# Order of the three split-precision products (high and low parts of weights and activations) in the general linear, value-projection and split down-projection matmul loops

A Trainium2 kernel in raw Bass, reviewed for correctness before it was run.

## The reference

~~~python
import math
import jax, jax.numpy as jnp
from jax import lax
import numpy as np
D_MODEL = 1024
BATCH = 1
SEQ = 256
DEPTH = 2
GRID_W = 64
CTX_LEN = 256
N_MIXERS = 4
Q_BLOCK = 128
CHUNK = 64
ROPE_THETA = 10000.0
NORM_EPS = 1e-6
N_MOD = 9
D_FF = 2816
DIFF_HEADS = 8
DIFF_HEAD_DIM = D_MODEL // DIFF_HEADS // 2
RET_HEADS = 4
RET_KEY_DIM = D_MODEL // RET_HEADS
RET_VAL_DIM = 2 * D_MODEL // RET_HEADS
HGRN_EXPAND = 128
HGRN_HEADS = D_MODEL // HGRN_EXPAND
HGRN_KEY_DIM = HGRN_EXPAND
HGRN_VAL_DIM = D_MODEL // HGRN_HEADS
GQA_HEAD_DIM = 128
GQA_Q_HEADS = D_MODEL // GQA_HEAD_DIM
GQA_KV_HEADS = 2
GQA_GROUP = GQA_Q_HEADS // GQA_KV_HEADS
kernel_name = "hybrid_interleaved_diffusion_trunk"
def _rms(x, eps=NORM_EPS):
    xf = x.astype(jnp.float32)
    return (xf * lax.rsqrt(jnp.mean(xf * xf, axis=-1, keepdims=True) + eps)).astype(x.dtype)
def _modulate(h, shift, scale):
    return _rms(h) * (1.0 + scale) + shift
def _split_mod(v):
    v = v.reshape(*v.shape[:-1], N_MOD, 1, D_MODEL)
    return [v[..., k, :, :] for k in range(N_MOD)]
def _swiglu(h, w13, w2):
    a, b = jnp.split(h @ w13, 2, axis=-1)
    return (jax.nn.silu(a) * b) @ w2
def _axial_rope_tables(n_tokens, head_dim):
    rows = n_tokens // GRID_W
    row = jnp.repeat(jnp.arange(rows, dtype=jnp.float32), GRID_W)
    col = jnp.tile(jnp.arange(GRID_W, dtype=jnp.float32), rows)
    nq = head_dim // 4
    inv = ROPE_THETA ** (-jnp.arange(nq, dtype=jnp.float32) * 2.0 / (head_dim // 2))
    ang = jnp.stack([row[:, None] * inv, col[:, None] * inv], axis=1)
    return jnp.cos(ang), jnp.sin(ang)
def _apply_rope(x, cos, sin):
    shp = x.shape
    xr = x.reshape(*shp[:-1], 2, 2, shp[-1] // 4)
    x1, x2 = xr[..., 0, :], xr[..., 1, :]
    extra = len(shp) - 3
    c = cos.reshape(cos.shape[0], *([1] * extra), 2, -1)
    s = sin.reshape(sin.shape[0], *([1] * extra), 2, -1)
    out = jnp.stack([x1 * c - x2 * s, x2 * c + x1 * s], axis=-2)
    return out.reshape(shp).astype(x.dtype)
def _to_blocks(t):
    B, T = t.shape[:2]
    return jnp.moveaxis(t.reshape(B, T // Q_BLOCK, Q_BLOCK, *t.shape[2:]), 1, 0)
def _from_blocks(t):
    nb, B, qb = t.shape[:3]
    return jnp.moveaxis(t, 0, 1).reshape(B, nb * qb, *t.shape[3:])
def _chunk_gla(q, k, v, log_a, s0):
    B, T, H, _ = q.shape
    n = T // CHUNK
    def chunks(t):
        return jnp.moveaxis(t.astype(jnp.float32).reshape(B, n, CHUNK, *t.shape[2:]), 1, 0)
    causal = jnp.tril(jnp.ones((CHUNK, CHUNK), dtype=bool))
    def step(state, inp):
        qc, kc, vc, lc = inp
        b = jnp.cumsum(lc, axis=1)
        b_last = b[:, -1]
        q_dec = qc * jnp.exp(b)
        k_dec = kc * jnp.exp(-b)
        att = jnp.where(causal, jnp.einsum('bchk,bshk->bhcs', q_dec, k_dec), 0.0)
        o = (jnp.einsum('bchk,bhkv->bchv', q_dec, state)
             + jnp.einsum('bhcs,bshv->bchv', att, vc))
        state = (jnp.exp(b_last)[..., None] * state
                 + jnp.einsum('bshk,bshv->bhkv', kc * jnp.exp(b_last[:, None] - b), vc))
        return state, o
    state, o = lax.scan(step, s0, (chunks(q), chunks(k), chunks(v), chunks(log_a)))
    o = jnp.moveaxis(o, 0, 1).reshape(B, T, H, v.shape[-1]).astype(v.dtype)
    return o, state
def _bidir_scan(q_c, v_c, dirs_c, q_l, v_l, dirs_l):
    B, _, H, dk = q_c.shape
    s0 = jnp.zeros((B, H, dk, v_c.shape[-1]), jnp.float32)
    rev = lambda t: t[:, ::-1]
    (kcf, lcf), (kcb, lcb) = dirs_c
    (klf, llf), (klb, llb) = dirs_l
    oc_f, s_f = _chunk_gla(q_c, kcf, v_c, lcf, s0)
    oc_b, s_b = _chunk_gla(rev(q_c), rev(kcb), rev(v_c), rev(lcb), s0)
    ol_f, _ = _chunk_gla(q_l, klf, v_l, llf, s_f)
    ol_b, _ = _chunk_gla(rev(q_l), rev(klb), rev(v_l), rev(llb), s_b)
    return oc_f + rev(oc_b), ol_f + rev(ol_b)
def _diff_attention(h_lat, h_ctx, w_in, w_out, lam, subln_g, layer_idx, need_ctx):
    H, d = DIFF_HEADS, DIFF_HEAD_DIM
    lam_init = 0.8 - 0.6 * math.exp(-0.3 * layer_idx)
    l32 = lam.astype(jnp.float32)
    lam_full = jnp.exp(jnp.sum(l32[0] * l32[1])) - jnp.exp(jnp.sum(l32[2] * l32[3])) + lam_init
    cos, sin = _axial_rope_tables(h_lat.shape[1], d)
    def project(h, rotate):
        B, T, _ = h.shape
        q, k, v = jnp.split(h @ w_in, 3, axis=-1)
        q = q.reshape(B, T, H, 2, d) * (d ** -0.5)
        k = k.reshape(B, T, H, 2, d)
        if rotate:
            q, k = _apply_rope(q, cos, sin), _apply_rope(k, cos, sin)
        return q, k, v.reshape(B, T, H, 2 * d)
    def attend(q, k, v):
        s = jnp.einsum('bqhjd,bshjd->bhjqs', q, k).astype(jnp.float32)
        p = jax.nn.softmax(s, axis=-1)
        a = (p[:, :, 0] - lam_full * p[:, :, 1]).astype(v.dtype)
        o = jnp.einsum('bhqs,bshe->bqhe', a, v)
        return _rms(o) * subln_g * (1.0 - lam_init)
    def out_proj(o):
        B, T = o.shape[:2]
        return o.reshape(B, T, D_MODEL) @ w_out
    ql, kl, vl = project(h_lat, True)
    qc, kc, vc = project(h_ctx, False)
    k_all = jnp.concatenate([kc, kl], axis=1)
    v_all = jnp.concatenate([vc, vl], axis=1)
    o_lat = _from_blocks(lax.map(lambda qb: attend(qb, k_all, v_all), _to_blocks(ql)))
    o_ctx = out_proj(attend(qc, kc, vc)) if need_ctx else None
    return out_proj(o_lat), o_ctx
def _retention(h_lat, h_ctx, w_in, w_out, decay_exp, need_ctx):
    H, dk, dv = RET_HEADS, RET_KEY_DIM, RET_VAL_DIM
    D = D_MODEL
    log_gamma = jnp.log1p(-jnp.exp2(-decay_exp.astype(jnp.float32)))
    cos, sin = _axial_rope_tables(h_lat.shape[1], dk)
    def project(h, rotate):
        B, T, _ = h.shape
        q, k, v, g = jnp.split(h @ w_in, [D, 2 * D, 4 * D], axis=-1)
        q = q.reshape(B, T, H, dk)
        k = k.reshape(B, T, H, dk) * (dk ** -0.5)
        if rotate:
            q, k = _apply_rope(q, cos, sin), _apply_rope(k, cos, sin)
        dirs = tuple((k, jnp.broadcast_to(log_gamma[r][None, None, :, None], (B, T, H, 1)))
                     for r in range(2))
        return q, v.reshape(B, T, H, dv), dirs, g
    ql, vl, dl, gl = project(h_lat, True)
    qc, vc, dc, gc = project(h_ctx, False)
    o_ctx, o_lat = _bidir_scan(qc, vc, dc, ql, vl, dl)
    def readout(o, g):
        B, T = o.shape[:2]
        return (jax.nn.silu(g) * _rms(o).reshape(B, T, 2 * D)) @ w_out
    return readout(o_lat, gl), (readout(o_ctx, gc) if need_ctx else None)
def _hgrn2(h_lat, h_ctx, w_in, w_out, lb_logits, norm_g, layer_idx, need_ctx):
    H, dk, dv = HGRN_HEADS, HGRN_KEY_DIM, HGRN_VAL_DIM
    p = jax.nn.softmax(lb_logits.astype(jnp.float32), axis=0)
    lb = (jnp.cumsum(p, axis=0) - p[0])[layer_idx].reshape(H, dk)
    def project(h):
        B, T, _ = h.shape
        q, i, g, zf, zb = jnp.split(h @ w_in, 5, axis=-1)
        q = jax.nn.silu(q).reshape(B, T, H, dk)
        def gate(z):
            f = lb + (1.0 - lb) * jax.nn.sigmoid(z.astype(jnp.float32).reshape(B, T, H, dk))
            return (1.0 - f, jnp.log(f))
        return q, i.reshape(B, T, H, dv), (gate(zf), gate(zb)), g
    ql, il, dl, gl = project(h_lat)
    qc, ic, dc, gc = project(h_ctx)
    o_ctx, o_lat = _bidir_scan(qc, ic, dc, ql, il, dl)
    def readout(o, g):
        B, T = o.shape[:2]
        return ((_rms(o) * norm_g).reshape(B, T, D_MODEL) * jax.nn.silu(g)) @ w_out
    return readout(o_lat, gl), (readout(o_ctx, gc) if need_ctx else None)
def _gqa(h_lat, h_ctx, w_in, w_out, q_g, k_g, need_ctx):
    Hk, G, d = GQA_KV_HEADS, GQA_GROUP, GQA_HEAD_DIM
    cos, sin = _axial_rope_tables(h_lat.shape[1], d)
    def project(h, rotate):
        B, T, _ = h.shape
        q, k, v = jnp.split(h @ w_in, [D_MODEL, D_MODEL + Hk * d], axis=-1)
        q = _rms(q.reshape(B, T, Hk, G, d)) * q_g * (d ** -0.5)
        k = _rms(k.reshape(B, T, Hk, d)) * k_g
        if rotate:
            q, k = _apply_rope(q, cos, sin), _apply_rope(k, cos, sin)
        return q, k, v.reshape(B, T, Hk, d)
    def attend(q, k, v):
        s = jnp.einsum('bqhgd,bshd->bhgqs', q, k).astype(jnp.float32)
        pr = jax.nn.softmax(s, axis=-1).astype(v.dtype)
        return jnp.einsum('bhgqs,bshd->bqhgd', pr, v)
    def out_proj(o):
        B, T = o.shape[:2]
        return o.reshape(B, T, D_MODEL) @ w_out
    ql, kl, vl = project(h_lat, True)
    qc, kc, vc = project(h_ctx, False)
    k_all = jnp.concatenate([kc, kl], axis=1)
    v_all = jnp.concatenate([vc, vl], axis=1)
    o_lat = _from_blocks(lax.map(lambda qb: attend(qb, k_all, v_all), _to_blocks(ql)))
    o_ctx = out_proj(attend(qc, kc, vc)) if need_ctx else None
    return out_proj(o_lat), o_ctx
def setup_inputs(seed: int = 0) -> dict:
    key = jax.random.key(seed)
    ks = jax.random.split(key, 32)
    D, F = D_MODEL, D_FF
    cnt = [len(range(m, DEPTH, N_MIXERS)) for m in range(N_MIXERS)]
    nA, nB, nC, nD = cnt
    def nrm(i, shape, scale):
        return jax.random.normal(ks[i], shape, jnp.float32) * scale
    gqa_in = D + 2 * GQA_KV_HEADS * GQA_HEAD_DIM
    return {
        "x": nrm(0, (BATCH, SEQ, D), 1.0),
        "c": nrm(1, (BATCH, D), 1.0),
        "ctx": nrm(2, (BATCH, CTX_LEN, D), 1.0),
        "c_ctx": nrm(3, (D,), 1.0),
        "mod_w": nrm(4, (DEPTH, D, N_MOD * D), 0.5 * D ** -0.5),
        "mod_b": nrm(5, (DEPTH, N_MOD * D), 0.02),
        "ffn1_w13": nrm(6, (DEPTH, D, 2 * F), D ** -0.5),
        "ffn1_w2": nrm(7, (DEPTH, F, D), F ** -0.5),
        "ffn2_w13": nrm(8, (DEPTH, D, 2 * F), D ** -0.5),
        "ffn2_w2": nrm(9, (DEPTH, F, D), F ** -0.5),
        "diff_w_in": nrm(10, (nA, D, 3 * D), D ** -0.5),
        "diff_w_out": nrm(11, (nA, D, D), D ** -0.5),
        "diff_lambda": nrm(12, (nA, 4, DIFF_HEAD_DIM), 0.1),
        "diff_subln_g": 1.0 + nrm(13, (nA, 2 * DIFF_HEAD_DIM), 0.02),
        "ret_w_in": nrm(14, (nB, D, 6 * D), D ** -0.5),
        "ret_w_out": nrm(15, (nB, 2 * D, D), (2 * D) ** -0.5),
        "ret_decay_exp": 5.0 + jnp.arange(RET_HEADS, dtype=jnp.float32) + nrm(16, (nB, 2, RET_HEADS), 0.1),
        "hgrn_w_in": nrm(17, (nC, D, 5 * D), D ** -0.5),
        "hgrn_w_out": nrm(18, (nC, D, D), D ** -0.5),
        "hgrn_lb_logits": nrm(19, (DEPTH, D), 0.1),
        "hgrn_norm_g": 1.0 + nrm(20, (nC, HGRN_VAL_DIM), 0.02),
        "gqa_w_in": nrm(21, (nD, D, gqa_in), D ** -0.5),
        "gqa_w_out": nrm(22, (nD, D, D), D ** -0.5),
        "gqa_q_norm_g": 1.0 + nrm(23, (nD, GQA_HEAD_DIM), 0.02),
        "gqa_k_norm_g": 1.0 + nrm(24, (nD, GQA_HEAD_DIM), 0.02),
        "final_norm_g": 1.0 + nrm(25, (D,), 0.02),
    }
def reference(x, c, ctx, c_ctx, mod_w, mod_b, ffn1_w13, ffn1_w2, ffn2_w13, ffn2_w2,
              diff_w_in, diff_w_out, diff_lambda, diff_subln_g,
              ret_w_in, ret_w_out, ret_decay_exp,
              hgrn_w_in, hgrn_w_out, hgrn_lb_logits, hgrn_norm_g,
              gqa_w_in, gqa_w_out, gqa_q_norm_g, gqa_k_norm_g,
              final_norm_g):
    cond_lat = jax.nn.silu(c)
    cond_ctx = jax.nn.silu(c_ctx)
    h, hc = x, ctx
    for i in range(DEPTH):
        kind, j = i % N_MIXERS, i // N_MIXERS
        need_ctx = i < DEPTH - 1
        ml = _split_mod(cond_lat @ mod_w[i] + mod_b[i])
        mc = _split_mod(cond_ctx @ mod_w[i] + mod_b[i])
        h = h + 0.5 * ml[2] * _swiglu(_modulate(h, ml[0], ml[1]), ffn1_w13[i], ffn1_w2[i])
        hc = hc + 0.5 * mc[2] * _swiglu(_modulate(hc, mc[0], mc[1]), ffn1_w13[i], ffn1_w2[i])
        a_l = _modulate(h, ml[3], ml[4])
        a_c = _modulate(hc, mc[3], mc[4])
        if kind == 0:
            o_l, o_c = _diff_attention(a_l, a_c, diff_w_in[j], diff_w_out[j], diff_lambda[j],
                                       diff_subln_g[j], i, need_ctx)
        elif kind == 1:
            o_l, o_c = _retention(a_l, a_c, ret_w_in[j], ret_w_out[j], ret_decay_exp[j], need_ctx)
        elif kind == 2:
            o_l, o_c = _hgrn2(a_l, a_c, hgrn_w_in[j], hgrn_w_out[j], hgrn_lb_logits,
                              hgrn_norm_g[j], i, need_ctx)
        else:
            o_l, o_c = _gqa(a_l, a_c, gqa_w_in[j], gqa_w_out[j], gqa_q_norm_g[j],
                            gqa_k_norm_g[j], need_ctx)
        h = h + ml[5] * o_l
        h = h + 0.5 * ml[8] * _swiglu(_modulate(h, ml[6], ml[7]), ffn2_w13[i], ffn2_w2[i])
        if need_ctx:
            hc = hc + mc[5] * o_c
            hc = hc + 0.5 * mc[8] * _swiglu(_modulate(hc, mc[6], mc[7]), ffn2_w13[i], ffn2_w2[i])
    return _rms(h) * final_norm_g
_drawn_inputs = setup_inputs
def setup_inputs(seed=0):
    import zlib
    import numpy as np
    out = dict(_drawn_inputs(seed))
    spreads = {}
    factors = {'diff_lambda': 3.766, 'diff_subln_g': 8.0, 'final_norm_g': 2.808}
    for name, (base, spread) in spreads.items():
        noise = np.random.default_rng([zlib.crc32(name.encode()), seed]).standard_normal(out[name].shape)
        drawn = base * np.exp(spread * noise) if base else spread * noise
        out[name] = __import__('jax').numpy.asarray(drawn.astype(out[name].dtype))
    for name, factor in factors.items():
        out[name] = (out[name] * factor).astype(out[name].dtype)
    return out
~~~

## The kernel before

This version passed the check below.

Parts that the change does not touch are left out, as marked.

~~~python
from contextlib import ExitStack
import concourse.bass as bass
from concourse import mybir
import numpy as np
ALU = mybir.AluOpType
ACT = mybir.ActivationFunctionType
AX = mybir.AxisListType
F32 = mybir.dt.float32
F32R = mybir.dt.float32r
P = 128
D = 1024
DT = D // P
LAT = 256
CTX = 256
TOK = LAT + CTX
TT = TOK // P
F = 2816
FT = F // P
DEPTH = 2
N_MOD = 9
MODT = N_MOD * DT
EPS = 1e-6
POOLED = 6
GRID_W = 64
THETA = 10000.0
CW = 256
W2_ROWS = (6, 5, 6, 5)
UP_PAIRS = F // CW
DH = 8
DD = 64
LAM_INIT = 0.8 - 0.6 * float(np.exp(np.float64(0.0)))
V = 4 * DH
TURN_LAG = 4
AT_SQUARE, AT_HI = TURN_LAG + 5, TURN_LAG + 10
AT_MEAN, AT_SCALE, AT_LO = TURN_LAG + 6, TURN_LAG + 7, TURN_LAG + 10
AT_TURN = TURN_LAG + 10
V_STEPS = 4 * (DH - 1) + AT_HI + 1
RH = 4
RK = 256
RV = 512
UNITS = DEPTH * MODT // 2
START_UNITS = 2 * DT // 2
START_ROW_SHIFTS = ()
START_ROWS = [(part, d) for d in range(DT) for part in ("scale", "shift") if part == "scale" or d in START_ROW_SHIFTS]
START_MADE = [("shift", d) for d in range(DT) if d not in START_ROW_SHIFTS]
UNIT_STEPS = 4
PIECE = DT * CW // 2
UP_UNITS = 2 * UP_PAIRS - 1
G_STEPS = 18
# ... lines 50 to 66 left out
def shape_constants():
# ... lines 68 to 70 left out
    parts = [np.eye(P, dtype=np.float32), swap_rows(DD // 4), gap,
             np.tile(dcos, (2, 1)), np.tile(dsin, (2, 1)), rcos[:P], rcos[P:], rsin[:P], rsin[P:]]
    return np.ascontiguousarray(np.concatenate(parts, axis=1))
COLUMNS = DEPTH * MODT + DT + 1 + 2 * DT
C_KEEP = 2 * P + LAT
C_DROPE = C_KEEP
C_RROPE = C_DROPE + 2 * LAT
C_ALL = C_RROPE + 4 * LAT
def plan():
    phases = []
    at = dict(q=0, sa=0, sb=0, n=0, x=0, u=0, xh=0, nm=0, st=0, sq=0, fold=0, half=0, xp=0, unit=START_UNITS, fa=0)
    def add(kind, q=0, s=0, sa=0, sb=0, n=0, x=0, u=0, **kw):
        phases.append(dict(kind=kind, **at, **kw))
# ... lines 84 to 86 left out
        if kind == "norm":
            parts = kw["T"] // LAT
            made = (dict(x=DT, xh=2 * DT, nm=DT, st=1, sq=DT) if at["n"] == 0 else
                    dict(xp=parts * DT // 2, xh=parts * DT, nm=parts * DT, st=parts, sq=POOLED + 2 * parts, fold=3 * parts - 2,
                         half=parts - 1))
        for key, v in dict(dict(q=q, sa=s + sa, sb=s + sb, n=n, x=x, u=u), **made).items():
# ... lines 93 to 131 left out
def trunk(nc, tokens, columns, cond_rows, row_params, mod_start, mod_rows, f1_w13, f1_w2, f2_w13, f2_w2,
# ... lines 133 to 137 left out
    with ExitStack() as stack:
        def sb(name, shape, dt=F32, where=stack):
            return where.enter_context(nc.sbuf_tensor(name, shape, dt))
        def sem(name):
            return stack.enter_context(nc.semaphore(name))
        hT = sb("hT", [P, DT, TOK])
        xh = sb("xh", [P, DT, TOK], F32R)
        xl = sb("xl", [P, DT, TOK], F32R)
        raw = sb("raw", [P, 4, PIECE])
        cond_row = raw[:, 2:4, :]
        wh = sb("wh", [P, 2, 8, CW], F32R)
        wl = sb("wl", [P, 2, 8, CW], F32R)
        tmp = sb("tmp", [P, 5, TOK])
        keep = sb("keep", [P, C_KEEP])
# ... lines 152 to 227 left out
        pt = stack.enter_context(nc.psum_tensor("pt", [P, 8, TOK], F32))
        SUM, BC = 7, 6
# ... lines 230 to 467 left out
        def _(act):
# ... lines 469 to 471 left out
            def split(pair, s, rows=DT, late=False, pieces=(0, 1)):
                act.wait_ge(chunk_done, 2 * pair + s - 1)
                for p in pieces:
                    part_rows, k0 = halves_of(rows)[p], p * halves_of(rows)[0]
                    slot = raw_slot(late, s, p)
                    act.wait_ge(raw_landed[slot], 16 * raw_count(late, pair, s))
                    nc.scalar.copy(flat(wh[:, s, k0:k0 + part_rows]), raw[:, slot, 0:part_rows * CW]).then_inc(hi_ready, 1)
            def tile_done(set_use, s, t, n):
                if t == 0:
# ... lines 481 to 524 left out
            def start_pieces(p):
                for s in range(2):
                    cut = slice(p * DT // 2, (p + 1) * DT // 2)
                    act.wait_ge(start_piece_landed[2 * p + s], 16)
                    nc.scalar.copy(flat(wh[:, s, cut]), modw_slot[:, s] if p else raw[:, s, :]).then_inc(hi_ready, 1)
            act.wait_ge(cols_landed, 16)
            nc.scalar.activation(cond[:].rearrange("p k j -> p (k j)"), cond_in, ACT.Silu).then_inc(cond_ready, 1)
# ... lines 532 to 537 left out
            for n_ph, ph in enumerate(phases):
                kind, q0, s0, T = ph["kind"], ph["q"], (ph["sa"], ph["sb"]), ph.get("T")
                late = is_late(ph)
                if kind == "norm":
                    n, m0 = ph["n"], ph["L"] * MODT + 3 * ph["sub"] * DT
                    if n == 0:
                        for k in range(DT):
# ... lines 545 to 547 left out
                            for b in range(2):
                                cut = slice(b * LAT, (b + 1) * LAT)
                                nc.scalar.activation(xh[:, k, cut], start_sq[k][:, cut], ACT.Identity, bias=modT[:, k, b:b + 1],
                                                     scale=sc1[:, k, b:b + 1]).then_inc(x_hi_done, 1)
                            if k >= 4:
# ... lines 553 to 565 left out
                    def half_tile(half, k):
                        cut = slice(half * LAT, (half + 1) * LAT)
                        act.wait_ge(normed, ph["nm"] + half * DT + k + 1)
                        nc.scalar.activation(xh[:, k, cut], tmp[:, k % 4, cut], ACT.Identity,
                                             bias=modT[:, m0 + k, half:half + 1]).then_inc(x_hi_done, 1)
                    if T == TOK:
# ... lines 572 to 668 left out
                elif kind == "diff_attn":
# ... lines 670 to 684 left out
                    def hi_o(h):
                        act.wait_ge(o_turned, h + 1)
                        nc.scalar.activation(xh[:, h, :], pt[:, SUM, :], ACT.Copy, scale=subg).then_inc(o_hi, 1)
                    for v in range(V_STEPS):
                        if TURN_LAG <= v < V + TURN_LAG:
# ... lines 690 to 726 left out
        def _(dve):
# ... lines 728 to 730 left out
            def rest(chunk, s, rows=DT, late=False, pieces=(0, 1)):
                for p in pieces:
                    part_rows, k0 = halves_of(rows)[p], p * halves_of(rows)[0]
                    cut = slice(k0, k0 + part_rows)
                    dve.wait_ge(hi_ready, 2 * chunk + p + 1)
                    nc.vector.tensor_tensor(flat(wl[:, s, cut]), raw[:, raw_slot(late, s, p), 0:part_rows * CW],
                                            flat(wh[:, s, cut].bitcast(F32)), ALU.subtract).then_inc(lo_ready, 1)
            def start_pieces(p):
                for s in range(2):
                    cut = slice(p * DT // 2, (p + 1) * DT // 2)
                    dve.wait_ge(hi_ready, 2 * p + s + 1)
                    nc.vector.tensor_tensor(flat(wl[:, s, cut]), modw_slot[:, s] if p else raw[:, s, :],
                                            flat(wh[:, s, cut].bitcast(F32)), ALU.subtract).then_inc(lo_ready, 1)
            def column_sum(dst, weights, j, products):
                return nc.vector.tensor_tensor_reduce(products[j], weights, cond_row[:, j, :], 1.0, 0.0, ALU.mult, ALU.add, dst)
# ... lines 746 to 763 left out
            def mean(dst, src, width):
                return nc.vector.tensor_scalar(dst, src, 1.0 / width, EPS, ALU.mult, ALU.add)
            def norm_mean(at, blocks, bank):
                dve.wait_ge(sum_ready, at + 1)
                mean(var[:, blocks], pt[:, bank, 0:blocks.stop - blocks.start], D).then_inc(var_ready, 1)
            def fold(ph, t, i, cut):
                if i == 0:
# ... lines 771 to 868 left out
            for n_ph, ph in enumerate(phases):
# ... lines 870 to 878 left out
                elif kind == "norm" and ph["n"] == 0:
# ... lines 880 to 886 left out
                    def start_lo(k):
                        dve.wait_ge(affine, 2 * (k + 1))
                        nc.vector.tensor_tensor(xl[:, k, :], tmp[:, k % 4, :], xh[:, k, :].bitcast(F32),
                                                ALU.subtract).then_inc(x_ready, 1)
                    start_pieces(0)
# ... lines 892 to 915 left out
                elif kind == "norm":
                    n, L, first = ph["n"], ph["L"], 3 * ph["sub"]
                    m0 = L * MODT + first * DT
                    before, after = ph["before"], phases[n_ph + 1]
                    def scaled_tile(half, k):
# ... lines 921 to 925 left out
                    def x_lo(half, k):
                        cut = slice(half * LAT, (half + 1) * LAT)
                        dve.wait_ge(x_hi_done, ph["xh"] + half * DT + k + 1)
                        rest_of = xl[:, k, cut] if T == TOK else xh[:, k, LAT:TOK]
                        nc.vector.scalar_tensor_tensor(rest_of, tmp[:, k % 4, cut], modT[:, m0 + k, half:half + 1],
                                                       xh[:, k, cut].bitcast(F32), ALU.add,
                                                       ALU.subtract).then_inc((x_even, x_odd)[k % 2], 1)
                    def half_mean(half):
                        norm_mean(ph["st"] + half, slice(half * LAT // P, (half + 1) * LAT // P), 4 + half)
                    dve.wait_ge(unit_ready, units_of(L, first + 1))
                    nc.vector.tensor_scalar(sc1[:], modT[:, m0 + DT:m0 + 2 * DT, :], 1.0, None, ALU.add).then_inc(sc_ready, 1)
                    def rests(k):
# ... lines 938 to 961 left out
                    if T == TOK:
# ... lines 963 to 967 left out
                        for k in range(DT):
# ... lines 969 to 971 left out
                            if after["kind"] == "ret_q" and k == 3:
                                rest(2 * (after["q"] + 1) + 1, 1, late=is_late(after))
                    if units_of(L, first + 2) <= ph["unit"] - START_UNITS:
                        gate_columns(ph)
                elif kind == "up":
# ... lines 977 to 1060 left out
                elif kind in ("diff_v", "ret_v"):
# ... lines 1062 to 1070 left out
                    else:
# ... lines 1072 to 1075 left out
                        decay_products(1)
                    def rope(r, bank, tile):
                        dve.wait_ge(swap_landed[r // 4], 16 * P * 4 // DD)
                        nc.vector.tensor_tensor(tmp[:, bank % 2, 0:LAT], other_rows[:, r, :], droped[:, 1], ALU.mult).then_inc(rope_terms, 1)
                        nc.vector.tensor_tensor(tile, tile, droped[:, 0], ALU.mult).then_inc(rope_terms, 1)
                        dve.wait_ge(rope_terms, 2 * r + 2)
                        nc.vector.tensor_tensor(tile, tile, tmp[:, bank % 2, 0:LAT], ALU.add).then_inc(roped, 1)
                    def rope_pair(p, s, tiles):
                        other = tmp[:, 2 * s, :].rearrange("p (k t) -> p k t", k=2)
# ... lines 1085 to 1109 left out
                elif kind == "diff_attn":
# ... lines 1111 to 1152 left out
                    def lo_o(h):
                        dve.wait_ge(o_hi, h + 1)
                        nc.vector.scalar_tensor_tensor(xl[:, h, :], pt[:, SUM, :], subg, xh[:, h, :].bitcast(F32),
                                                       ALU.mult, ALU.subtract).then_inc(x_ready, 1)
                    for v in range(V_STEPS):
# ... lines 1158 to 1207 left out
                                                ALU.mult).then_inc(rscaled, 1)
                elif kind == "ret_gate":
                    dve.wait_ge(rscaled, RH)
                    def gate_pair(i):
                        for s in range(2):
                            if not (isinstance(i, int) and s == 0):
                                rest(2 * (q0 + i + 1) + s, s, late=late)
                            for t in range(2):
                                dve.wait_ge(evac[s], 2 * (s0[s] + i) + t + 1)
                                dve.wait_ge(x_ready, ph["x"] + 4 * i + 2 * s + t - 1)
                                nc.vector.tensor_tensor(tmp[:, 2 + t, 0:LAT], tmp[:, t, 0:LAT],
                                                        row(orawr, 4 * i + 2 * s + t), ALU.mult).then_inc(gated, 1)
                            for t in range(2):
                                tile = 4 * i + 2 * s + t
                                dve.wait_ge(gate_hi, tile + 1)
                                nc.vector.tensor_tensor(row(ol, tile), tmp[:, 2 + t, 0:LAT], row(oh, tile).bitcast(F32),
                                                        ALU.subtract).then_inc(x_ready, 1)
                    gate_pair(0)
                    with dve.Fori(1, 4) as i:
                        gate_pair(i)
        @block.tensor
        def _(pe):
            def products_beside(bank, w_hi, w_lo, both, a, b):
                if not a:
                    nc.tensor.matmul(bank[:, 0:LAT], w_lo, both[:, 0:LAT], start=False, stop=False)
                ins = nc.tensor.matmul(bank, w_hi, both, start=a, stop=b)
                if a:
                    ins = nc.tensor.matmul(bank[:, 0:LAT], w_lo, both[:, 0:LAT], start=False, stop=False)
                return ins
            def products(chunk, s, out_set, use, nk, hi, lo, T, start, stop, between=None, by_row=None, weights=None):
                w_hi, w_lo = weights or (wh[:, s], wl[:, s])
                def one(t, k, parts):
                    a, b = start and k == 0, stop and k == nk - 1
                    cut = slice(t * P, (t + 1) * P)
                    bank = pt[:, 2 * out_set + t, 0:T]
                    if lo is None and "hi" in parts:
                        if t == 0:
                            piece(chunk, k)
                        if a:
                            claim(out_set, use, t)
                        return products_beside(pt[:, 2 * out_set + t, :], w_hi[:, k, cut], w_lo[:, k, cut], hi(k), a, b)
                    if lo is None:
                        return None
                    if "hi" in parts:
                        if t == 0:
                            piece(chunk, k)
                        if a:
                            claim(out_set, use, t)
                    if "hi" in parts:
                        nc.tensor.matmul(bank, w_hi[:, k, cut], hi(k), start=a, stop=False)
                        nc.tensor.matmul(bank, w_lo[:, k, cut], hi(k), start=False, stop=False)
                    if "lo" in parts:
                        return nc.tensor.matmul(bank, w_hi[:, k, cut], lo(k), start=False, stop=b)
                if by_row and lo is None:
                    for k in range(nk):
                        by_row[0](k)
                        a = one(0, k, ("hi",))
                        b = one(1, k, ("hi",))
                    if stop:
                        a.then_inc(first_tile_done[out_set], 1)
                elif by_row:
                    for k in range(nk):
                        by_row[0](k)
                        one(0, k, ("hi",))
                        one(1, k, ("hi",))
                        by_row[1](k)
                        a = one(0, k, ("lo",))
                        b = one(1, k, ("lo",))
                    if stop:
                        a.then_inc(first_tile_done[out_set], 1)
                else:
                    for k in range(nk):
                        a = one(0, k, ("hi", "lo"))
                    if stop:
                        a.then_inc(first_tile_done[out_set], 1)
                    if between:
                        between()
                    for k in range(nk):
                        b = one(1, k, ("hi", "lo"))
                b.then_inc(chunk_done, 1)
            def claim(s, set_use, t):
                if not (isinstance(set_use, int) and set_use == 0):
                    pe.wait_ge(evac[s], 2 * set_use - 1 + t)
            def piece(chunk, k):
                for p, row0 in enumerate((0, halves_of(DT)[0])):
                    if k == row0:
                        pe.wait_ge(lo_ready, 2 * chunk + p + 1)
            def start_tile(tile):
                if START_MADE.index(tile) >= 3:
                    pe.wait_ge(start_shifted, START_MADE[START_MADE.index(tile) - 3][1] + 1)
                for k in range(DT):
                    ins = nc.tensor.matmul(start_out(tile), start_w[tile][:, k, :], cond[:, k, :],
                                           start=(k == 0), stop=(k == DT - 1))
                ins.then_inc(start_made, 1)
            def start_products(d):
                halves = TOK // LAT
                for s in range(2):
                    pe.wait_ge(lo_ready, 2 * (d // (DT // 2)) + s + 1)
                    if s == 0:
                        pe.wait_ge(x_hi_done, halves * (d + 1))
                    for t in range(2):
                        cut, bank = slice(t * P, (t + 1) * P), pt[:, 2 * s + t, :]
                        nc.tensor.matmul(bank, wh[:, s, d, cut], xh[:, d, :], start=(d == 0), stop=False)
                        nc.tensor.matmul(bank, wl[:, s, d, cut], xh[:, d, :], start=False, stop=False)
                pe.wait_ge(x_ready, d + 1)
                for s in range(2):
                    for t in range(2):
                        cut, bank = slice(t * P, (t + 1) * P), pt[:, 2 * s + t, :]
                        ins = nc.tensor.matmul(bank, wh[:, s, d, cut], xl[:, d, :], start=False, stop=(d == DT - 1))
                        if d == DT - 1:
                            ins.then_inc((first_tile_done[s], chunk_done)[t], 1)
# ... lines 1319 to 1338 left out
            def x_tiles(T):
                return (lambda k: xh[:, k, 0:T]), (lambda k: xl[:, k, 0:T])
            def sum_r(h):
                parts = 1 if h < RH - 1 else 2
# ... lines 1343 to 1358 left out
            def linear_pair(ph, i, T, beside=(), extra=False):
                hi, lo = x_tiles(T)
                if ph["kind"] == "up" and T == LAT:
                    hi, lo = (lambda k: xh[:, k, :]), None
                for s in range(2):
                    products(2 * (ph["q"] + i) + s, s, s, (ph["sa"], ph["sb"])[s] + i, DT, hi, lo, T, True, True,
                             beside[s] if s < len(beside) else None,
                             weights=(extra_hi, extra_lo) if extra and s == 0 else None)
            def first_pair(ph, halves, second):
                norm = ph["before"]
                if norm["T"] == LAT:
                    for s in range(2):
                        for k in range(DT):
                            piece(2 * ph["q"] + s, k)
                            pe.wait_ge((x_even, x_odd)[k % 2], norm["xp"] + k // 2 + 1)
                            for t in range(2):
                                if k == 0:
                                    claim(s, (ph["sa"], ph["sb"])[s], t)
                                cut = slice(t * P, (t + 1) * P)
                                ins = products_beside(pt[:, 2 * s + t, :], wh[:, s, k, cut], wl[:, s, k, cut], xh[:, k, :],
                                                      k == 0, k == DT - 1)
                                if k == DT - 1:
                                    ins.then_inc((first_tile_done[s], chunk_done)[t], 1)
                    return
                for half in halves:
                    cut = slice(half * LAT, (half + 1) * LAT)
                    for s in range(2):
                        for k in range(DT):
                            if half == 0:
                                piece(2 * ph["q"] + s, k)
                            pe.wait_ge(x_hi_done, norm["xh"] + half * DT + k + 1)
                            for t in range(2):
                                if half == 0 and k == 0:
                                    claim(s, (ph["sa"], ph["sb"])[s], t)
                                for w in (wh, wl):
                                    nc.tensor.matmul(pt[:, 2 * s + t, cut], w[:, s, k, t * P:(t + 1) * P], xh[:, k, cut],
                                                     start=(k == 0 and w is wh), stop=False)
                            pe.wait_ge((x_even, x_odd)[k % 2], norm["xp"] + half * DT // 2 + k // 2 + 1)
                            for t in range(2):
                                ins = nc.tensor.matmul(pt[:, 2 * s + t, cut], wh[:, s, k, t * P:(t + 1) * P], xl[:, k, cut],
                                                       start=False, stop=(k == DT - 1))
                                if half == halves[-1] and k == DT - 1:
# ... lines 1401 to 1443 left out
            pe.wait_ge(rstd_ready, 1)
            for b in range(TT):
                ins = nc.tensor.matmul(pt[:, BC, b * P:(b + 1) * P], rstd[:, b:b + 1].broadcast_to([P, P]), ident,
                                       start=True, stop=True)
            ins.then_inc(bcast_ready, 1)
            pe.wait_ge(cond_row_ready, 1)
            for d in range(DT):
                if ("shift", d + 1) in START_MADE:
                    pe.wait_ge(start_landed[d + 1], 32)
                    start_tile(("shift", d + 1))
                start_products(d)
            for ph in phases:
                kind, q0, s0, T = ph["kind"], ph["q"], (ph["sa"], ph["sb"]), ph.get("T")
                if kind == "final" or kind == "norm" and T == LAT:
                    half_sums(ph, 0)
                    half_spread(ph, 0)
                elif kind == "up":
                    if q0:
                        first_pair(ph, range(T // LAT), T == TOK)
                    else:
                        linear_pair(ph, 1, T, extra=True)
                    with pe.Fori(1 if q0 else 2, UP_PAIRS) as i:
                        linear_pair(ph, i, T)
                elif kind in ("diff_qk", "ret_q", "ret_k", "ret_gate"):
                    count, T = {"diff_qk": (4, TOK), "ret_q": (2, LAT), "ret_k": (2, TOK), "ret_gate": (4, LAT)}[kind]
                    if kind == "diff_qk":
                        first_pair(ph, (0, 1), True)
                    if kind == "ret_q":
                        first_pair(ph, (0,), True)
                    if kind == "ret_k":
                        pe.wait_ge(x_even, ph["xp"])
                        pe.wait_ge(x_odd, ph["xp"])
                    if kind == "ret_gate":
                        linear_pair(ph, 0, T, [lambda: sum_r(RH - 1), spread_r])
                    with pe.Fori(0 if kind == "ret_k" else 1, count) as i:
                        linear_pair(ph, i, T)
                    if kind == "diff_qk":
                        pe.wait_ge(unit_step, UNIT_STEPS * (ph["unit"] + ph["units"] - START_UNITS))
                elif kind in ("diff_v", "ret_v"):
                    diff = kind == "diff_v"
                    count = 2 if diff else 4
                    def natural_pair(i, first, last=False):
                        for s in range(2):
                            pe.wait_ge(lo_ready, 2 * (2 * (q0 + i) + s + 1))
                            claim(s, s0[s] + i, 1)
                            for n in range(TT):
                                at = pt[:, 2 * s + n // 2, (n % 2) * CW:(n % 2 + 1) * CW]
                                cut = slice(n * P, (n + 1) * P)
                                for k in range(DT):
                                    nc.tensor.matmul(at, xh[:, k, cut], wh[:, s, k, :], start=(k == 0), stop=False)
                                    nc.tensor.matmul(at, xh[:, k, cut], wl[:, s, k, :], start=False, stop=False)
                                    ins = nc.tensor.matmul(at, xl[:, k, cut], wh[:, s, k, :], start=False, stop=(k == DT - 1))
                                if n == 1:
                                    ins.then_inc(first_tile_done[s], 1)
                                if n == 1 and s == 1 and last:
                                    pe.wait_ge(evac[0], 2 * (s0[0] + count))
                                    pe.wait_ge(roped, DH + 1)
                                    score(0, 0)
                            ins.then_inc(chunk_done, 1)
                    natural_pair(0, True)
                    if diff:
                        natural_pair(1, False, last=True)
                    else:
                        with pe.Fori(1, count) as i:
                            natural_pair(i, False)
                elif kind == "diff_attn":
                    def turn_probs(u, b):
                        k0 = 0 if u % 2 == 0 else TT // 2
                        pe.wait_ge(mixed, 2 * u + b + 1)
                        if u or b:
                            pe.wait_ge(probs_ready, 2 * u + b)
                        for k in range(k0, TT):
                            ins = turn(pt[:, 4, k * P:(k + 1) * P], ex(u, b)[:, 0, (k - k0) * P:(k - k0 + 1) * P])
                        ins.then_inc(probs_turned, 1)
                    def values(u):
                        h, g = u // 2, u % 2
                        k0 = 0 if g == 0 else TT // 2
                        pe.wait_ge(probs_ready, 2 * u + 2)
                        if g == 0 and h >= 2:
                            pe.wait_ge(o_scaled, h - 1)
                        for b in range(LAT // P):
                            at = g * LAT + b * P
                            for k in range(k0, TT):
                                ins = nc.tensor.matmul(pt[:, 5 + h % 2, at:at + P], aTd[:, u % 2, k, b * P:(b + 1) * P],
                                                       vd[:, k, h * P:(h + 1) * P], start=(k == k0), stop=(k == TT - 1))
                        ins.then_inc(pv_done, 1)
                    for s in range(2):
                        pe.wait_ge(evac[s], 2 * s0[s])
                    pe.wait_ge(roped, 16)
                    for v in range(V_STEPS):
                        if 0 < v < V:
                            score(v // 2, v % 2)
                        if TURN_LAG <= v < V + TURN_LAG:
                            turn_probs((v - TURN_LAG) // 2, (v - TURN_LAG) % 2)
                        if TURN_LAG + 2 <= v < V + TURN_LAG + 2 and (v - TURN_LAG) % 2 == 0:
                            values((v - TURN_LAG) // 2 - 1)
                        if AT_TURN <= v < AT_TURN + 4 * (DH - 2) and (v - AT_TURN) % 4 == 0:
                            turn_head((v - AT_TURN) // 4)
                elif kind == "ret_attn":
                    def score_r(h):
                        b0 = 2 * (h % 2)
# ... lines 1545 to 1569 left out
                        values_r(h)
                        if h:
                            sum_r(h - 1)
                elif kind == "down":
                    nc_, x0, u0 = len(ph["rows"]), ph["x"], ph["u"]
                    if ph["f"] and T == LAT:
                        hi, lo = (lambda k: uh[:, k, :]), None
                    elif ph["f"]:
                        hi, lo = (lambda k: uh[:, k, 0:T]), (lambda k: ul[:, k, 0:T])
                    elif ph["L"] == 0:
                        hi, lo = x_tiles(T)
                    else:
                        hi, lo = (lambda k: ohl[:, k, :]), None
                    ready, upto = (u_ready, u0 - FT) if ph["f"] else (x_ready, x0 - sum(ph["rows"]))
                    for m in range((3 if ph["split"] else 4) * nc_):
                        j, e = divmod(m, nc_)
                        k0, rows_, g = first_row(ph, e), ph["rows"][e], j % 2
                        by_row = None
                        h_, l_ = (lambda k, k0=k0: hi(k0 + k)), (lo and (lambda k, k0=k0: lo(k0 + k)))
                        if m == 0 and not ph["f"]:
                            def row_before(k):
                                if ph["L"] == 0:
                                    for at, h in ((1, DH - 2), (4, DH - 1)):
                                        if k == at:
                                            turn_head(h)
                                pe.wait_ge(ready, upto + k + 1)
                            by_row = (row_before, lambda k: None)
                        elif j == 0:
                            pe.wait_ge(ready, upto + k0 + rows_)
                        products(2 * q0 + m, m % 2, g, s0[g] + j // 2, rows_, h_, l_, T, e == 0, e == nc_ - 1, by_row=by_row)
                    if ph["split"]:
                        norm = phases[phases.index(ph) + 1]
                        passes = last_group(ph)
                        halves = [half for _, _, half in passes]
                        first_end = len(passes) - 1 - halves[::-1].index(0)
                        sums_at, spread_at = {4: ((0, 3), (1, 3)), 1: ((0, 4), (1, 2))}[nc_]
                        for i, (m, e, half) in enumerate(passes):
                            cut = slice(half * LAT, (half + 1) * LAT)
                            first, final = half not in halves[:i], half not in halves[i + 1:]
                            fresh = all(m != before for before, _, _ in passes[:i])
                            spent = all(m != after for after, _, _ in passes[i + 1:])
                            for t in range(2):
                                if first:
                                    claim(half, s0[half] + 2 - half, t)
                                bank = pt[:, 2 * half + t, 0:LAT]
                                for k in range(ph["rows"][e]):
                                    if t == 0 and fresh:
                                        piece(2 * q0 + m, k)
                                    kk, w_cut = first_row(ph, e) + k, slice(t * P, (t + 1) * P)
                                    nc.tensor.matmul(bank, wh[:, m % 2, k, w_cut], hi(kk)[:, cut], start=(first and k == 0), stop=False)
                                    nc.tensor.matmul(bank, wl[:, m % 2, k, w_cut], hi(kk)[:, cut], start=False, stop=False)
                                    ins = nc.tensor.matmul(bank, wh[:, m % 2, k, w_cut], lo(kk)[:, cut], start=False,
                                                           stop=(final and k == ph["rows"][e] - 1))
                                    if i == first_end + 1 and (t, k) == sums_at:
                                        half_sums(norm, 0)
                                    if i == first_end + 1 and (t, k) == spread_at:
                                        half_spread(norm, 0)
                                if t == 0 and final:
                                    ins.then_inc(first_tile_done[half], 1)
                            if spent:
                                ins.then_inc(chunk_done, 1)
                            elif final:
                                ins.then_inc(half_done, 1)
def chunked(w):
    *lead, k, n = w.shape
    w = w.reshape(*lead, k // P, P, n // CW, CW)
    return np.moveaxis(w, -2, -4).swapaxes(-2, -3).reshape(*lead, n // CW, P, k // P * CW)
def columns_of(v):
    return np.asarray(v).reshape(-1, P).T
def laid_out(inputs):
    a = {name: np.asarray(v) for name, v in inputs.items()}
    both = np.concatenate([a["x"][0], a["ctx"][0]])
    cond = np.stack([a["c"][0], a["c_ctx"]])
    ret_cols = np.concatenate([np.arange(2 * D).reshape(-1, RK)[:, rope_order()].reshape(-1), np.arange(2 * D, a["ret_w_in"].shape[2])])
    first = a["mod_w"][0][:, 0:D].reshape(DT, P, DT, P)
    return {
        "tokens": both.T.reshape(DT, P, TOK).transpose(1, 0, 2),
        "columns": np.concatenate([columns_of(a["mod_b"]), columns_of(a["final_norm_g"]), columns_of(a["diff_subln_g"]),
                                   cond.reshape(2, DT, P).transpose(2, 1, 0).reshape(P, 2 * DT)], axis=1),
        "cond_rows": cond.reshape(1, 2 * D),
        "row_params": np.concatenate([a["diff_lambda"].reshape(-1), a["ret_decay_exp"].reshape(-1)]),
        "mod_start": first.transpose(2, 1, 0, 3).reshape(DT, P, D),
        "mod_rows": a["mod_w"].transpose(0, 2, 1).reshape(DEPTH, MODT, P, D),
        "ffn1_w13": chunked(a["ffn1_w13"]), "ffn1_w2": chunked(a["ffn1_w2"]),
        "ffn2_w13": chunked(a["ffn2_w13"]), "ffn2_w2": chunked(a["ffn2_w2"]),
        "diff_w_in": chunked(a["diff_w_in"][0]), "diff_w_out": chunked(a["diff_w_out"][0]),
        "ret_w_in": chunked(a["ret_w_in"][0][:, ret_cols]), "ret_w_out": chunked(a["ret_w_out"][0]),
        "shape_constants": shape_constants(),
    }
def kernel(**inputs):
    import concourse.bacc as bacc
    from concourse.bass_utils import run_bass_kernel_spmd
    nc = bacc.Bacc("TRN2", target_bir_lowering=False, num_devices=1)
    arrays, args = {}, []
    for name, a in laid_out(inputs).items():
        a = np.ascontiguousarray(a)
        arrays[f"in_{name}"] = a
        args.append(nc.dram_tensor(f"in_{name}", a.shape, mybir.dt.from_np(a.dtype), kind="ExternalInput").ap())
    out = nc.dram_tensor("latent_out", (P, DT, LAT), F32, kind="ExternalOutput").ap()
    trunk(nc, *args, out)
# ... lines 1670 to 1672 left out
~~~

## The change

Each fp32 product is built from three float32r matmuls: high by high, low weights by high activations, and high weights by low activations. The change issues them so that neighbouring matmuls share an operand and the high-by-high product sits between the two corrections. Each group still opens its PSUM accumulation on its first matmul and closes it on its last. Waits, bank claims and completion signals stay as they were.

~~~diff
--- before.py
+++ after.py
@@ -1253,10 +1253,10 @@
                             piece(chunk, k)
                         if a:
                             claim(out_set, use, t)
                     if "hi" in parts:
-                        nc.tensor.matmul(bank, w_hi[:, k, cut], hi(k), start=a, stop=False)
-                        nc.tensor.matmul(bank, w_lo[:, k, cut], hi(k), start=False, stop=False)
+                        nc.tensor.matmul(bank, w_lo[:, k, cut], hi(k), start=a, stop=False)
+                        nc.tensor.matmul(bank, w_hi[:, k, cut], hi(k), start=False, stop=False)
                     if "lo" in parts:
                         return nc.tensor.matmul(bank, w_hi[:, k, cut], lo(k), start=False, stop=b)
                 if by_row and lo is None:
                     for k in range(nk):
@@ -1489,11 +1489,11 @@
                             for n in range(TT):
                                 at = pt[:, 2 * s + n // 2, (n % 2) * CW:(n % 2 + 1) * CW]
                                 cut = slice(n * P, (n + 1) * P)
                                 for k in range(DT):
-                                    nc.tensor.matmul(at, xh[:, k, cut], wh[:, s, k, :], start=(k == 0), stop=False)
-                                    nc.tensor.matmul(at, xh[:, k, cut], wl[:, s, k, :], start=False, stop=False)
-                                    ins = nc.tensor.matmul(at, xl[:, k, cut], wh[:, s, k, :], start=False, stop=(k == DT - 1))
+                                    nc.tensor.matmul(at, xl[:, k, cut], wh[:, s, k, :], start=(k == 0), stop=False)
+                                    nc.tensor.matmul(at, xh[:, k, cut], wh[:, s, k, :], start=False, stop=False)
+                                    ins = nc.tensor.matmul(at, xh[:, k, cut], wl[:, s, k, :], start=False, stop=(k == DT - 1))
                                 if n == 1:
                                     ins.then_inc(first_tile_done[s], 1)
                                 if n == 1 and s == 1 and last:
                                     pe.wait_ge(evac[0], 2 * (s0[0] + count))
@@ -1615,10 +1615,10 @@
                                 for k in range(ph["rows"][e]):
                                     if t == 0 and fresh:
                                         piece(2 * q0 + m, k)
                                     kk, w_cut = first_row(ph, e) + k, slice(t * P, (t + 1) * P)
-                                    nc.tensor.matmul(bank, wh[:, m % 2, k, w_cut], hi(kk)[:, cut], start=(first and k == 0), stop=False)
-                                    nc.tensor.matmul(bank, wl[:, m % 2, k, w_cut], hi(kk)[:, cut], start=False, stop=False)
+                                    nc.tensor.matmul(bank, wl[:, m % 2, k, w_cut], hi(kk)[:, cut], start=(first and k == 0), stop=False)
+                                    nc.tensor.matmul(bank, wh[:, m % 2, k, w_cut], hi(kk)[:, cut], start=False, stop=False)
                                     ins = nc.tensor.matmul(bank, wh[:, m % 2, k, w_cut], lo(kk)[:, cut], start=False,
                                                            stop=(final and k == ph["rows"][e] - 1))
                                     if i == first_end + 1 and (t, k) == sums_at:
                                         half_sums(norm, 0)
~~~

## The check

The check is the build for the chip, then a run in the instruction-level simulator with its race detector on. The run must end, and the outputs must be finite and agree with the reference within bounds. The ways it can end:

A. it passes
B. a data race: two accesses to the same memory (SBUF, PSUM or DRAM) that nothing orders, a PSUM bank conflict among them
C. a semaphore race: a wait that different increments can meet, or an increment or clear that is not ordered with a wait and can change what the wait sees
D. deadlock or hang: instructions wait on each other for ever, whether the build finds the cycle, the simulator stops, or the run times out
E. NaN or inf turns up in an output or on the way
F. wrong values: finite, but they differ from the reference by more than the check allows
G. a read of memory that was never written or still holds another tile's data, or an access out of bounds
H. the build refuses the kernel: no space, an operand or instruction that the hardware rules do not allow, or a check of the builder such as low-precision accumulation
I. the chip stops the program with an error

## The review, before the run

The patch permutes three matmuls inside three accumulation loops. It adds no wait, increment, buffer or address. The questions are whether an operand is now read before its wait, whether the start flag still sits on the first matmul, and whether the signalling matmul is still the last.

**Low weights read first in `products`.** This deserves the least trust, because `wl` is the last buffer to be produced.
- `piece(chunk, k)` runs before the first matmul and waits on `lo_ready`, not `hi_ready`: `pe.wait_ge(lo_ready, 2 * chunk + p + 1)`.
- DVE raises `lo_ready` on the subtract that writes `wl`, after it has waited for ACT's `hi_ready`. One wait therefore covers `wh` and `wl`.
- `piece` waits at the first row of each half, for t == 0 only. In the tile-by-tile path, t == 1 runs after every t == 0 row. In the `by_row` path, `one(0, k, ...)` precedes `one(1, k, ...)`.
- `extra_hi` and `extra_lo` follow the same path. No wait stood between their two reads before, so swapping them cannot expose either.

**PSUM start flags.**
- `start=a` moved with the first position. The `w_hi` matmul now has `start=False` and accumulates. `claim` still precedes the start.
- In the split down-projection, `start=(first and k == 0)` is on the `wl` matmul, which is first in issue order, and both later ones have `start=False`. The output slice is the same for all three.
- If a start flag had stayed on the second matmul, it would have discarded the first product. That does not happen in any of the three places.

**`natural_pair`.**
- The start is on the `xl`·`wh` matmul and the stop on the `xh`·`wl` matmul at k = 7.
- For s = 0, the n = 0 and n = 1 groups share bank 0, in columns 0:256 and 256:512. The Trainium skill's PSUM page says a start clears the written bits of the whole bank but leaves the data. Group n = 0 has finished its 24 matmuls before n = 1 starts, so nothing is lost, as before.

**`xl` readiness in `natural_pair`.** There is no per-row wait here, and `xl` is now the first read.
- `diff_v` follows `diff_qk`, whose `first_pair` waits on `x_even`/`x_odd` through both halves.
- `ret_v` follows `ret_k`, which waits on both semaphores up to `ph["xp"]`.
- PE runs in program order, so `xl` is complete by then.

**`hi`/`lo` in the down projections.** `row_before` waits on `x_ready`, or `ready` is waited for at j == 0. In the attention output, `lo_o` raises `x_ready` after `hi_o` wrote `xh`, so both parts are present. The split passes come after the earlier groups have waited for all their rows.

**Completion and reuse.**
- `products` still returns the third matmul, so `first_tile_done` and `chunk_done` fire after all reads.
- `ins` is still the third matmul in the other two loops, including the `half_done` case.
- TensorE matmuls complete in program order (the skill's TensorE page), so ACT's rewrite of `wh` after `chunk_done` and DVE's rewrite of `wl` after that remain ordered.
- Increment counts per trip are unchanged, so the `Fori` waits stay balanced.

**Mid-group insertions.** `half_sums` and `half_spread` still run after the third matmul of a row, and `score(0, 0)` after group n = 1. None falls between reordered matmuls.

**Shapes and dtypes.** Stationary slices stay [128, 128]. Moving slices stay 256 or 512 wide. Operands are still float32r pairs and outputs fp32. No `lo is None` path changed.

**Numerics.** The same three products per k are summed, so only fp32 rounding order moves. For each loop the multiset is hi·hi, lo·hi and hi·lo, with none duplicated or dropped. The correction terms are small, so the shift is at rounding level.

Chances: A 96%, B 1%, C 0.3%, D 0.4%, E 0.3%, F 1.2%, G 0.4%, H 0.3%, I 0.1%.

Forecast: A

## The result

The version passed the check. It also gave the right result on a Trainium2 chip.

## Which parts matter

Each of these was run through the same check:

- the change without its part at lines 1257 to 1258 (from `nc.tensor.matmul(bank, w_hi[:, k, cut], hi(k), start=a, stop=False)`) of the kernel before: passed the check
- the change without its part at lines 1493 to 1495 (from `nc.tensor.matmul(at, xh[:, k, cut], wh[:, s, k, :], start=(k == 0), st`) of the kernel before: passed the check
- the change without its part at lines 1619 to 1620 (from `nc.tensor.matmul(bank, wh[:, m % 2, k, w_cut], hi(kk)[:, cut], start=(`) of the kernel before: passed the check

## Why

The change permutes three matmuls in each of three accumulation loops and touches nothing else. It holds because no operand moved ahead of the wait that covers it. The group's opening flag also stayed in first issue position, and its completing instruction in last.

**Low weights read first.** In `products` and the split passes the first matmul now reads `wl`.
- The wait before it is `pe.wait_ge(lo_ready, 2 * chunk + p + 1)` in `piece`.
- DVE raises `lo_ready` on the subtract that writes `wl`, after its own `dve.wait_ge(hi_ready, 2 * chunk + p + 1)`. One wait therefore covers both halves of the weights.
- Had `piece` waited on `hi_ready` first and on `lo_ready` only between the two matmuls, after the swap the first matmul could have read `wl` before it was written (not run).

**Low activations read first.** In `natural_pair` the first matmul now reads `xl`, and the loop has no per-row wait for it.
- For `diff_v`, the cover is `first_pair` in `diff_qk`, which waits on `x_even` and `x_odd` for every row of both halves.
- For `ret_v`, it is `pe.wait_ge(x_even, ph["xp"])` and its `x_odd` twin in `ret_k`.
- PE issues in order, so those waits still hold here.

**Start flags.** `start=a`, `start=(k == 0)` and `start=(first and k == 0)` each remain on the first matmul issued.
- Had `start=a` travelled with `w_hi` into second place, the first row block's `w_lo` product would have been overwritten. That is a lost correction term (not run).
- Had the flag in `natural_pair` travelled with its old carrier, `xh`·`wh`, into second place, the first row block's `xl`·`wh` correction would have been lost in the same way. Put on `xh`·`wl` at the end, it would have wiped that block's main product too, a large error (neither was run).
- The two groups sharing a bank in `natural_pair` run one after the other. The second start clears written bits but leaves the finished data alone.

**Completion.** `one` still returns its third matmul, and `ins` is still bound to the third in the other two loops.
- In `natural_pair`, had `ins =` stayed with `xl`·`wh`, now the first of the three, `chunk_done` would have been raised before the last reads of `wh` and `wl` and the last two writes to the bank (not run).
- As written, `act.wait_ge(chunk_done, 2 * pair + s - 1)` still means that the previous chunk in slot `s` has been fully read.

**Values.** Each loop sums the same three products per row block, so only the fp32 rounding order moves.

**What the runs decide.** The whole change passed with the race detector on. Each of the three variants with one part put back also passed, so no part depends on another being present.

They do not settle how far the outputs moved within the bounds, nor whether the new order is faster. No timing is shown. The producers of `ul`, the body of `halves_of` and the order of the phases in `plan` are among the lines left out, so for them the runs are the evidence.

## On a chip

The value question is closed for the run made: the version gave the right result on a Trainium2 chip. Whether putting the two products that share a stationary operand next to each other saves weight-load time is not shown by any run. In `natural_pair` those two, which share `xh`, were neighbours already.

## The review in hindsight

The forecast was right. The deciding step was to ask which semaphore guards the operand that moved to the front: "waits on `lo_ready`, not `hi_ready`", together with DVE's own wait on `hi_ready`. The same question was put to `xl` in `natural_pair`, where the loop has no per-row wait, and was answered from the preceding phases.

The check that the start flag stayed with the position rather than with the operand closed the other main way to fail. The check on which matmul `ins` names closed the early release of weight slots.

One small slip: "`products` still returns the third matmul" names the wrong function. `products` returns nothing. The inner `one` returns the third matmul, and `products` hangs the increments on it through `a` and `b`. The conclusion is unaffected.

## What to carry to other kernels

When matmuls inside an accumulation group are reordered, check three things: the start flag is on the first one issued, the stop flag and the increment are on the last, and every operand moved earlier is covered by a wait before its new place. A wait on the last-produced buffer covers the earlier ones where its producer itself waited for them to complete, as DVE does here on `hi_ready`. Where a loop has no wait for an operand, find the earlier phase on the same engine that waited for it, and check that nothing has rewritten the buffer since. By the skill's PSUM page a matmul with the start flag overwrites its output whatever earlier ones wrote, and the chip raises no error. In a run on the chip it would take a comparison of values to show it, and a lost correction term may be too small even for that.
